# A change to a kernel

A Trainium2 kernel in raw Bass. Each change is traced through the code before it is run; then its result is given, and at the end why.

## The inputs

From the reference program:

~~~python
D_MODEL = 1024
BATCH = 1
SEQ = 1024
DEPTH = 1
DEC_BATCH = 8
DEC_SEQ = 1
PAST_LEN = 8192
PAGE_SIZE = 128
D_CONV = D_MODEL // 2
CONV_W = 31
D_GMLP = D_MODEL // 2
GMLP_HEADS = 8
GMLP_HEAD_DIM = D_GMLP // GMLP_HEADS
CHUNK = 128
IN_W = 2 * D_CONV + 2 * D_GMLP + 2 * D_MODEL
PEER_HEADS = 8
N_KEYS = 128
N_EXPERTS = N_KEYS * N_KEYS
D_KEY = 256
TOPK = 16
PEER_BLOCK = 128
EPS = 1e-6
kernel_name = "hybrid_conv_gmlp_peer_adaln_step"
_drawn_inputs = setup_inputs
def setup_inputs(seed: int = 0) -> dict:
    key = jax.random.key(seed)
    ks = jax.random.split(key, 32)
    def nrm(k, shape, scale):
        return scale * jax.random.normal(k, shape, jnp.float32)
    L = DEPTH
    return {
        "x_prompt": nrm(ks[0], (BATCH, SEQ, D_MODEL), 1.0),
        "x_sample": nrm(ks[1], (DEC_BATCH, DEC_SEQ, D_MODEL), 1.0),
        "state_conv": nrm(ks[2], (DEPTH, DEC_BATCH, CONV_W - 1, D_CONV), 0.5),
        "c_prompt": nrm(ks[3], (BATCH, D_MODEL), 1.0),
        "c_sample": nrm(ks[4], (DEC_BATCH, D_MODEL), 1.0),
        "w_ada": nrm(ks[5], (L, D_MODEL, 6 * D_MODEL), 0.5 * D_MODEL ** -0.5),
        "b_ada": nrm(ks[6], (L, 6 * D_MODEL), 0.02),
        "g_mix": 1.0 + nrm(ks[7], (L, D_MODEL), 0.05),
        "w_in": nrm(ks[8], (L, D_MODEL, IN_W), D_MODEL ** -0.5),
        "w_dw": nrm(ks[9], (L, CONV_W, D_CONV), CONV_W ** -0.5),
        "b_dw": nrm(ks[10], (L, D_CONV), 0.02),
        "g_cn": 1.0 + nrm(ks[11], (L, D_CONV), 0.05),
        "b_cn": nrm(ks[12], (L, D_CONV), 0.02),
        "w_conv_out": nrm(ks[13], (L, D_CONV, D_MODEL), D_CONV ** -0.5),
        "g_v": 1.0 + nrm(ks[14], (L, D_GMLP), 0.05),
        "b_v": nrm(ks[15], (L, D_GMLP), 0.02),
        "w_s": nrm(ks[16], (L, GMLP_HEADS, CHUNK, CHUNK), CHUNK ** -0.5),
        "b_s": 1.0 + nrm(ks[17], (L, GMLP_HEADS, CHUNK), 0.1),
        "w_gmlp_out": nrm(ks[18], (L, D_GMLP, D_MODEL), D_GMLP ** -0.5),
        "w_out": nrm(ks[19], (L, D_MODEL, D_MODEL), D_MODEL ** -0.5),
        "g_ffn": 1.0 + nrm(ks[20], (L, D_MODEL), 0.05),
        "w_q": nrm(ks[21], (L, D_MODEL, PEER_HEADS * D_KEY), D_MODEL ** -0.5),
        "k1": nrm(ks[22], (L, N_KEYS, D_KEY // 2), (D_KEY // 2) ** -0.5),
        "k2": nrm(ks[23], (L, N_KEYS, D_KEY // 2), (D_KEY // 2) ** -0.5),
        "u_tab": nrm(ks[24], (L, N_EXPERTS, D_MODEL), D_MODEL ** -0.5),
        "v_tab": nrm(ks[25], (L, N_EXPERTS, D_MODEL), (PEER_HEADS * TOPK) ** -0.5),
        "g_final": 1.0 + nrm(ks[26], (D_MODEL,), 0.05),
    }
def setup_inputs(seed=0):
    import zlib
    import numpy as np
    out = dict(_drawn_inputs(seed))
    spreads = {}
    factors = {'b_dw': 8.0,
     'g_cn': 8.0,
     'b_cn': 8.0,
     'b_v': 2.855,
     'b_s': 3.538,
     'g_ffn': 8.0,
     'w_q': 4.125,
     'k1': 4.097,
     'k2': 4.193,
     'u_tab': 4.589,
     'v_tab': 4.108}
    for name, (base, spread) in spreads.items():
        noise = np.random.default_rng([zlib.crc32(name.encode()), seed]).standard_normal(out[name].shape)
        drawn = base * np.exp(spread * noise) if base else spread * noise
        out[name] = __import__('jax').numpy.asarray(drawn.astype(out[name].dtype))
    for name, factor in factors.items():
        out[name] = (out[name] * factor).astype(out[name].dtype)
    return out
~~~

## The kernel

This version passes the check below. Parts that the changes do not touch are left out, as marked.

~~~python
from contextlib import ExitStack
import numpy as np
import concourse.bass as bass
from concourse import mybir
D = 1024
NP = 1024
NS = 8
NT = NP + NS
P = 128
KC = D // P
DC = 512
CC = DC // P
W = 31
NB = NP // P
NBT = NB + 1
H = 8
HD = 64
NCH = 2 * H
TOP = 16
NKEY = 128
EPS = 1e-6
ROWS = [16, 8, 5, 4, 3, 2, 2, 2] + [1] * 8
NC = sum(ROWS)
LOW = -3.0e38
NSLOT = H * TOP
RING = 5
RING_1 = RING + 8
PIECE = 1024
STARTS = [0, 2, 5]
NB1 = STARTS[-1]
NBL = NBT - NB1
SB = NBL - 1
GT = (NBL - 1) * P + NS
NBG = max(b - a for a, b in zip(STARTS, STARTS[1:]))
NBM = max(NBG, NBL)
GX = max(NBG * P, GT)
AW = max(NBG, NBL - 1) * P + W - 1
ROWS_1, ROWS_2 = 8, 10
LAST = len(STARTS)
QUAD = 32
NQ = P // QUAD
PAIRS = NSLOT * P // (2 * P)
HALF = PAIRS // 2
SPAIRS = NS // 2
NPAIRS = NB * PAIRS + SPAIRS
SAMPLE_AT = (NB - 1) * PAIRS
ROUTE_PIECES = 10
NORM_STEP = 2
WIDE_AT = NB1 * PAIRS
PE_BASE, DVE_BASE = 1.6, 3.0
ROUTE_LOADS = [1.6, 1.6, 3.9, 3.6, 5.5, 5.5, 5.5, 8.4, 0.7, 3.5]
class Group:
    def to(self, name, n):
        return self.S[name], self.base.get(name, 0) + n
def totals(g):
    nb, ng = g.nb, g.ng
    out = {}
    for names, n in (("sum_sq xs_ready xT_mm nT_done", 2 * nb), ("mean_sq root", 2),
                     ("gate_mm lin_mm sig_a a_done u_mm u_done", CC * ng), ("sig_y y_done", CC),
                     ("v_mm v_stat v_root v_done sg_mm sg_done t2b_mm n2_done sm_diff sm_exp routes", nb),
                     ("conv", CC * W), ("gb_mm ob_mm sig_b mb_done ga_mm oa_mm sig_g m_done", KC * ng),
                     ("mean_mm sq_act var_mm std_act", ng), ("yc yn_done gt_mm gt_done tables", 1),
                     ("wo_mm x1_done", 4 * nb), ("q_mm", NCH * ng), ("q_done s_mm s_done", NCH)):
        out |= dict.fromkeys(names.split(), n)
    return out
def gap(n):
    for _ in range(n):
        yield
def place(at):
    if SAMPLE_AT <= at < SAMPLE_AT + SPAIRS:
        return None, 0, at - SAMPLE_AT
    at -= SPAIRS if at >= SAMPLE_AT else 0
    return at // PAIRS, at % PAIRS // HALF, at % HALF
def half_start(h):
    return HALF * h + (SPAIRS if h >= 2 * (NB - 1) else 0)
def buffer_plan():
    plan, uses, newest = [], [0] * ROWS_2, [None] * ROWS_2
    for at in range(NPAIRS):
        tiles = []
        for _ in range(2):
            free = range(ROWS_1 if at < WIDE_AT else ROWS_2)
            r = min(free, key=lambda i: -1 if newest[i] is None else newest[i])
            tiles.append((r, uses[r], newest[r]))
            uses[r] += 1
            newest[r] = at
        plan.append(tiles)
    return plan
PLAN = buffer_plan()
def build(nc, t):
    f32, u32 = mybir.dt.float32, mybir.dt.uint32
    ALU, ACT, AX = mybir.AluOpType, mybir.ActivationFunctionType, mybir.AxisListType
    ctx = ExitStack()
    with ctx:
        def sb(name, shape, dt=f32):
            return ctx.enter_context(nc.sbuf_tensor(name, shape, dt))
        def part(area, at, *shape):
            names = "abc"[:len(shape)]
            spec = "p (%s) -> p %s" % (" ".join(names), " ".join(names))
            return area[:, at:at + int(np.prod(shape))].rearrange(spec, **dict(zip(names, shape)))
# ... lines 100 to 103 left out
        squares = part(big, 6 * 2 * D, KC * GX // D, D)
        more_rows = sb("more_rows", [P, (ROWS_1 - 6) * 2 * D]) if ROWS_1 > 6 else None
        tables_at = 2 * NBG * H * NC
        mbuf_size = max(KC * GX, tables_at + NBG * H * TOP + H * NC, NBL * H * TOP + H * NC + 2 * TOP * NC)
# ... lines 108 to 146 left out
        gate = sb("gate", [P, 4, NQ, QUAD])
        gate_n = sb("gate_n", [P, NSLOT])
        sigc = gate[:, 0, :, :].rearrange("p a b -> p (a b)")[:, 0:KC * (1 + NS)].rearrange("p (k n) -> p k n", k=KC)
        wd = sb("wd", [P, 8, QUAD])
        mask = sb("mask", [P, QUAD])
# ... lines 152 to 154 left out
        eye8 = sb("eye8", [P, NS, NS])
# ... lines 156 to 172 left out
        gel = sb("gel", [P, 8])
        idxs = sb("idxs", [P, NS], u32)
        gsT = keys[:, 1, 0:NS]
        sT = keys[:, 0, 0:64].rearrange("p (a b) -> p a b", a=2)
        wmask = keys[:, 0, 64:64 + NS * NS].rearrange("p (a b) -> p a b", a=NS)
        def row(r):
            if r < 6:
                return big[:, r * 2 * D:(r + 1) * 2 * D]
            if r < ROWS_1:
                return more_rows[:, (r - 6) * 2 * D:(r - 5) * 2 * D]
            if r < 8:
                return big[:, (12 + 2 * (r - ROWS_1)) * D:(14 + 2 * (r - ROWS_1)) * D]
            return w1[:, 0:2 * D] if r == 8 else arena[:, 0:2 * D]
        ps = ctx.enter_context(nc.psum_tensor("ps", [P, 8, 512], f32))
        def bank2(b):
            return ps[:, b:b + 2, :].rearrange("p b n -> p (b n)")
        def pair(i):
            return 2 + 2 * (i % 3)
# ... lines 191 to 194 left out
        S = {n: ctx.enter_context(nc.semaphore(n)) for n in group_names}
        S |= {f"{n}{g}": ctx.enter_context(nc.semaphore(f"{n}{g}")) for n in ("x_in", "out_x1") for g in range(1, LAST + 1)}
        for n in """c_in small_in gfin_in consts masked sigmoid_c silu ada_mm ada_row adaT_mm mod_done
# ... lines 198 to 200 left out
            S[n] = ctx.enter_context(nc.semaphore(n))
        s_piece = [ctx.enter_context(nc.semaphore(f"piece{i}")) for i in range(RING_1)]
        s_row = [ctx.enter_context(nc.semaphore(f"rows{i}")) for i in range(ROWS_2)]
        def width(b):
            return P if b < NB else NS
# ... lines 206 to 225 left out
        GROUPS = []
# ... lines 227 to 231 left out
        before = {g.n: GROUPS[g.n - 2] for g in GROUPS[1:]}
        def group_of(b):
            return GROUPS[max(i for i in range(LAST) if STARTS[i] <= b)]
        def cols(b):
            i = b - group_of(b).blocks[0]
            return slice(i * P, i * P + width(b))
        w_in, pieces, first_piece = t["w_in"], [], {}
        ada_piece = []
        def half_pieces(kind, src, i, done, count):
            for rows in range(2):
                pieces.append((kind, src, 2 * i + rows, done, count))
        def ada_pieces(lo, hi):
            for i in range(lo, hi):
                ada_piece.append(len(pieces))
                half_pieces("ada", t["w_ada"], i, S["ada_mm"], i + 1)
# ... lines 247 to 270 left out
        def piece(n):
            k = KC if pieces[n][0] in ("in", "wq") else KC // 2
            return home(n).rearrange("p (k n) -> p k n", k=k)
        def rows_of(n, c):
            return piece(n + c // (KC // 2))[:, c % (KC // 2), :]
# ... lines 276 to 283 left out
        def home(n):
            slot = slot_of[n]
            if slot < RING:
                return wring[:, slot * PIECE:(slot + 1) * PIECE]
            if slot < RING + 4:
                return big[:, (8 + slot - RING) * D:(9 + slot - RING) * D]
            return xr[:, slot - RING - 4, :]
        def norm_loads(g):
            yield from [(0.1, 0.1)] * (g.nb + 7)
            yield from [(1.5, 2.0)] * (2 * g.nb)
# ... lines 294 to 326 left out
        def later_turns(g):
            return [(g, turn) for turn in range(1, g.nb)]
# ... lines 329 to 373 left out
        def x1_again(b):
            return homes[b]
        gfin = homes[NBT]
        finals = list(range(NB - 1)) + [NB, NB - 1]
        SMALL_IN = 16 * (4 + CC + 2 * H + 2)
        block = ctx.enter_context(nc.Block())
        @block.sync
        def _(sp):
# ... lines 382 to 385 left out
            def load(n):
                kind, src, col, _, _ = pieces[n]
                if user_ahead[n] is not None:
                    done, count = pieces[user_ahead[n]][3:]
                    sp.wait_ge(done, count)
                sp.dma_start(home(n), src[col]).then_inc(s_piece[slot_of[n]], 16)
# ... lines 392 to 399 left out
            for h in range(H):
                at = slice(HD * (h % 2), HD * (h % 2) + HD)
                sp.dma_start(bs[at, h // 2, :], t["b_s"][h:h + 1, :].broadcast_to([HD, P])).then_inc(S["small_in"], 16)
                sp.dma_start(w00[at, h // 2:h // 2 + 1], t["w_s00"][h:h + 1, :].broadcast_to([HD, 1])
                             ).then_inc(S["small_in"], 16)
            for i, name in enumerate(("g_v", "b_v")):
                sp.dma_start(rowv[:, i, :], t[name].broadcast_to([P, DC])).then_inc(S["small_in"], 16)
            def spill(g):
                sp.wait_ge(*g.to("x1_done", 4 * g.nb))
                for b in g.blocks:
                    w = width(b)
                    sp.dma_start(t["x1_rows"][b * P:b * P + w, :], g.xn[0:w, b - g.blocks[0], :]).then_inc(g.S["out_x1"], 16)
            def with_spill(n, g):
                load(n)
                if pieces[n][0] == "wq" and pieces[n][2] == 3:
                    spill(g)
            def bring_x(g):
                for b in g.blocks:
                    sp.dma_start(xn1[:, b, :], t["x"][b * P:(b + 1) * P, :]).then_inc(g.S["x_in"], 16)
# ... lines 419 to 451 left out
            sp.wait_ge(S["out_hist"], 16 * (1 + CC))
            sp.wait_ge(*GL.to("routes", GL.nb))
            for g in GROUPS:
                sp.wait_ge(*g.to("out_x1", 16 * g.nb))
            for b in range(NBT):
                w = width(b)
                sp.dma_start(x1_again(b)[0:w, :], t["x1_rows"][b * P:b * P + w, :]).then_inc(S["x1_back"], 16)
            sp.dma_start(gfin, t["g_final"].broadcast_to([P, D])).then_inc(S["gfin_in"], 16)
            for n, b in enumerate(finals):
                w = width(b)
# ... lines 462 to 465 left out
        def _(pe):
            mmul = nc.tensor.matmul
            def arrived(n):
                pe.wait_ge(s_piece[slot_of[n]], 16 * (turn_of[n] + 1))
            def ada_turn(n):
                pe.wait_ge(S["ada_row"], n + 1)
                for j in range(2):
                    at = (2 * n + j) * (1 + NS)
                    mm = mmul(ps[:, 1, at:at + 1 + NS], mod_rows[:, (2 * n + j) * P:(2 * n + j + 1) * P],
                              mask[:, 0:1 + NS], start=True, stop=True)
                mm.then_inc(S["adaT_mm"], 1)
# ... lines 477 to 494 left out
            def front(g):
                s, tg, ng, nb = g.S, g.tg, g.ng, g.nb
                n = first_piece[g.n]
                def tiles(n, col, gi, out, done, src=nT, k=KC):
                    for c in range(k):
                        mm = mmul(out, piece(n)[:, c, col:col + P], src[:, c, gi * tg:(gi + 1) * tg],
                                  start=(c == 0), stop=(c == k - 1))
                        if c == k - 1:
                            mm.then_inc(done, 1)
                        if c % 4 == 3:
                            yield
                def norm(turn):
                    yield from gap(nb + 8)
                    for i, b in enumerate(g.blocks):
                        w = width(b)
                        pe.wait_ge(*g.to("xs_ready", turn * nb + i + 1))
                        if i >= 3:
                            pe.wait_ge(*g.to("nT_done", turn * nb + i - 2))
                        for c in range(KC):
                            mm = nc.tensor.transpose(bank2(pair(i))[:, c * P:c * P + w], xs[0:w, i % 2, c * P:(c + 1) * P],
                                                     ident[0:w, 0:w])
                        mm.then_inc(s["xT_mm"], 1)
                        yield from gap(2)
# ... lines 518 to 660 left out
                for ch in range(NCH + 3):
# ... lines 662 to 669 left out
                    if ch >= 2 and ch - 2 < NCH:
# ... lines 671 to 674 left out
                        for i in range(g.nf):
                            mm = mmul(ps[:, 6 + k % 2, i * P:(i + 1) * P], qbuf[:, k % 2, i * P:(i + 1) * P],
                                      keys[:, k % 2, :], start=True, stop=True)
                        mm.then_inc(s["s_mm"], 1)
                    yield
                yield from gap(4)
                if g.n == LAST:
                    pe.wait_ge(*g.to("q_done", NCH))
                    for ch in range(NCH):
                        mm = mmul(ps[0:NS, 2 + ch // 4, (ch % 4) * P:(ch % 4 + 1) * P], qs[:, ch, :], keys[:, ch % 2, :],
                                  start=True, stop=True)
                    mm.then_inc(S["qs_mm"], 1)
                    pe.wait_ge(*g.to("s_done", NCH))
                    for c in range(KC):
                        mm = nc.tensor.transpose(bank2(6)[0:NS, c * P:(c + 1) * P], mod[:, 5 * KC + c, 1:1 + NS], ident[:])
                    mm.then_inc(s["gt_mm"], 1)
                yield from gap(36)
            for _ in front(G1):
                pass
            def value(at):
                b, half, m = place(at)
                rows = [row(tile[0]) for tile in PLAN[at]]
                pe.wait_ge(S["weights"], at + 1)
                if b is None:
                    if m == 0:
                        pe.wait_ge(S["acc_read"], 2 * (NB - 1) - 1)
                    for k in (2 * m, 2 * m + 1):
                        for h in range(2):
                            mm = mmul(ps[QUAD * h:QUAD * h + NS, 0, :], wmask[:, k, :],
                                      rows[k % 2][:, D + 512 * h:D + 512 * (h + 1)],
                                      start=(k == 0), stop=(k == NS - 1))
                else:
                    if m == 0 and at == half_start(2 * (NB - 1)):
                        pe.wait_ge(S["acc_read"], 2 * (NB - 1) + 1)
                    elif m == 0 and 2 * b + half >= 2:
                        pe.wait_ge(S["acc_read"], 2 * b + half - 1)
                    for h in range(2):
                        for jj in range(2):
                            j = 2 * h + jj
                            mm = mmul(ps[QUAD * j:QUAD * (j + 1), half, :], wd[:, 2 * (at % 4) + jj, :],
                                      rows[jj][:, D + 512 * h:D + 512 * (h + 1)],
                                      start=(m == 0), stop=(m == HALF - 1))
                mm.then_inc(S["rows_used"], 1)
            def sample_x(k):
                if k >= 3:
                    pe.wait_ge(S["dots"], SAMPLE_AT + (k - 3) // 2 + 1)
                for half in range(2):
                    mm = mmul(ps[:, pair(k) + half, :], ident[0:NS, k:k + 1].broadcast_to([NS, P]),
                              xn2[0:NS, SB, 512 * half:512 * (half + 1)], start=True, stop=True)
                mm.then_inc(S["xb_mm"], 1)
            made = [0]
            def begin(at):
                b, _, m = place(at)
                if b is None:
                    while made[0] < min(NS, max(3, 2 * m + 2)):
                        sample_x(made[0])
                        made[0] += 1
            beside_peer(begin, value, {g.n: front(g) for g in GROUPS[1:]}, lambda at: None, share=0.5)
        @block.scalar
        def _(act_):
            ac = nc.scalar.activation
            k_ = [0]
            act_.wait_ge(S["c_in"], 64)
            ac(sigc, cT[:, :, 0:1 + NS], ACT.Sigmoid).then_inc(S["sigmoid_c"], 1)
            def ada_rows(lo, hi):
                for i in range(lo, hi):
                    act_.wait_ge(S["ada_mm"], i + 1)
                    ac(mod_rows[:, i * 256:(i + 1) * 256], ps[:, 7 * (i % 2), 0:256], ACT.Copy
                       ).then_inc(S["ada_row"], 1)
            def replicate(h, c):
                b, half = h // 2, h % 2
                j, q = 2 * half + c // NQ, c % NQ
                if c == 0:
                    g = group_of(b)
                    act_.wait_ge(*g.to("n2_done", b - g.blocks[0] + 1))
                    if h >= 2:
                        act_.wait_ge(S["dots"], half_start(h - 2) + HALF)
                xn = xn1[:, b, :] if b < NB1 else xn2[:, b - NB1, :]
                made = ac(xr[QUAD * q:QUAD * (q + 1), j, :], xn[QUAD * j:QUAD * (j + 1), :], ACT.Copy)
                if c == 7:
                    made.then_inc(S["xr_ready"], 1)
            def front(g):
                s, tg, ng, nb = g.S, g.tg, g.ng, g.nb
                if g.n >= 2:
                    yield from gap(2)
                def norm(turn):
                    for i, b in enumerate(g.blocks):
                        w = width(b)
                        x = (x_first if g.n == LAST and turn == 0 else g.xn)[0:w, i, :]
                        n_sq = KC * GX // D
                        out = squares[0:w, i % n_sq, :]
# ... lines 766 to 770 left out
                        if i >= n_sq:
                            act_.wait_ge(*g.to("sum_sq", turn * nb + i - n_sq + 1))
                        ac(out, x, ACT.Square, accum_out=stat[0:w, 0, b:b + 1]).then_inc(s["sum_sq"], 1)
                        yield
                    yield from gap(2)
                    act_.wait_ge(*g.to("mean_sq", turn + 1))
                    lo, hi = g.blocks[0], g.blocks[-1] + 1
                    ac(stat[:, 1, lo:hi], stat[:, 0, lo:hi], ACT.Sqrt).then_inc(s["root"], 1)
                    if g.n == 1 and turn == 0:
                        ada_rows(0, 8)
# ... lines 781 to 786 left out
                for i in range(CC * ng):
# ... lines 788 to 793 left out
                    k_[0] += 1
                    ac(sig[:, i % 2, 0:tg], ps[:, pair(i), 0:tg], ACT.Tanh, scale=0.5).then_inc(S["act_chain"], 1)
                    act_.wait_ge(S["act_chain"], k_[0])
                    ac(sig[:, i % 2, 0:tg], sig[:, i % 2, 0:tg], ACT.Copy, scale=0.5, bias=0.5).then_inc(s["sig_a"], 1)
                    yield
                yield from gap(5)
                if g.n >= 2:
                    act_.wait_ge(*before[g.n].to("routes", before[g.n].nb))
                for i in range(CC * ng):
                    c, gi = i // ng, i % ng
                    yield
                    act_.wait_ge(*g.to("u_mm", i + 1))
                    ac(uT[:, c, gi * tg:(gi + 1) * tg], ps[:, 2 + i % 6, 0:tg], ACT.Copy).then_inc(s["u_done"], 1)
                    yield
                yield from gap(5)
                for i in range(nb + 2):
                    yield
                    if i >= 2:
                        b = g.blocks[i - 2]
                        w = width(b)
                        act_.wait_ge(*g.to("v_stat", i - 1))
                        ac(vroot[0:w, b:b + 1], mv[0:w, b, 1:2], ACT.Sqrt, bias=eps[0:w, :]).then_inc(s["v_root"], 1)
                    yield from gap(3)
                if g.n == 1:
                    ada_rows(8, 16)
                yield from gap(4 + 2 * nb + 5)
                def gates(gate_sem, sig_sem, done):
                    for i in range(KC * ng):
                        yield from gap(2)
                        act_.wait_ge(*g.to(gate_sem, i + 1))
                        if i >= 2:
                            act_.wait_ge(*g.to(done, i - 1))
                        ac(sig[:, i % 2, 0:tg], ps[:, pair(i), 0:tg], ACT.Tanh, scale=0.5).then_inc(s[sig_sem], 1)
                        yield
                    yield from gap(5)
# ... lines 829 to 835 left out
                for gi in range(ng):
                    at = slice(gi * tg, (gi + 1) * tg)
                    ac(ysq[:, :, at], yT[:, :, at], ACT.Square).then_inc(s["sq_act"], 1)
                    yield
                yield from gap(3)
                act_.wait_ge(*g.to("var_mm", ng))
                for gi in range(ng):
                    ac(rbc[:, gi * tg:(gi + 1) * tg], ps[:, 4 + gi, 0:tg], ACT.Sqrt, bias=eps[:]).then_inc(s["std_act"], 1)
                yield from gap(4)
                act_.wait_ge(*g.to("yn_done", 1))
# ... lines 846 to 857 left out
                elif g.n == LAST:
                    act_.wait_ge(*g.to("v_done", nb))
                    act_.wait_ge(*g.to("sg_done", nb))
                    ac(gts, bank2(6)[0:NS, :], ACT.Copy, scale=0.5)
                ac(g.gt1, bank2(2), ACT.Copy, scale=0.5).then_inc(s["gt_done"], 1)
                yield from gap(2)
                yield from gap(8 * nb + 3)
                yield from norm(1)
                yield from gap(5)
                for i, b in enumerate(g.blocks):
# ... lines 868 to 870 left out
                    if i == 0:
                        act_.wait_ge(*g.to("out_x1", 16 * nb))
                    ac(g.xn[0:w, i, :], bank2(pair(i))[0:w, :], ACT.Copy).then_inc(s["n2_done"], 1)
                    yield
                yield from gap(3)
# ... lines 876 to 892 left out
                if g.n == LAST:
                    act_.wait_ge(*g.to("gt_mm", 2))
                    act_.wait_ge(*g.to("x1_done", 4 * nb))
                    ac(gts, bank2(6)[0:NS, :], ACT.Copy).then_inc(s["gt_done"], 1)
                yield from gap(11 + 8 * ng if g.n == LAST else 11)
                next(g.numerators)
                yield from gap(5)
            def numerators(g):
                for turn, i in enumerate(g.order):
                    act_.wait_ge(*g.to("sm_diff", turn + 1))
                    ac(gate_n[:], gate_n[:], ACT.Exp).then_inc(g.S["sm_exp"], 1)
                    yield
            for g in GROUPS:
                g.numerators = numerators(g)
            for _ in front(G1):
                pass
            def gelu(at):
                c = 2 * (at % 4)
                if at >= 4:
                    act_.wait_ge(S["rows_used"], at - 3)
                act_.wait_ge(S["dots"], at + 1)
                if place(at)[0] is None:
                    last = ac(gel[:, c:c + 2], act[:, c:c + 2], ACT.Gelu)
                else:
                    for jj in range(2):
                        last = ac(wd[:, c + jj, :], mask[:], ACT.Gelu, scale=act[:, c + jj:c + jj + 1])
                last.then_inc(S["gelu"], 1)
            def square(n):
                b = finals[n]
                w = width(b)
                act_.wait_ge(S["x2_done"], n + 1)
                if n >= 2:
                    act_.wait_ge(S["fin_sq"], n - 1)
                ac(part(w2, 0, 2, D)[0:w, n % 2, :], x1_again(b)[0:w, :], ACT.Square, accum_out=stat[0:w, 0, n:n + 1]
                   ).then_inc(S["fin_sq"], 1)
            def root(turn, lo, hi):
                act_.wait_ge(S["fin_ms"], turn)
                ac(stat[:, 1, lo:hi], stat[:, 0, lo:hi], ACT.Sqrt).then_inc(S["fin_root"], 1)
            exps = {route_pieces[first + 6]: g for g, _, first in routing}
            copies = {half_start(h - 1) + 20 + c: (h, c) for h in range(2, 2 * NB) for c in range(8)}
            last_block = half_start(2 * (NB - 1))
            def extra(at):
                if at in exps:
                    next(exps[at].numerators)
                if at in copies:
                    replicate(*copies[at])
                n, rest = divmod(at - last_block - 1, NORM_STEP)
                if rest == 0 and 3 <= n < NB + 3:
                    square(n - 3)
                if rest == 0 and n == NB + 4:
                    root(1, 0, NB)
# ... lines 944 to 947 left out
        def _(pool):
# ... lines 949 to 954 left out
            gp.iota(iota[:], [[1, NC]], base=0, channel_multiplier=0, allow_small_or_imprecise_dtypes=True)
            gp.memset(eye8[:], 0.0).then_inc(S["pool_chain"], 1)
            pool.wait_ge(S["pool_chain"], 1)
            gp.affine_select(out=eye8[:], in_=eye8[:], compare_op=ALU.not_equal, fill=1.0, base=0,
# ... lines 959 to 962 left out
            gp.affine_select(out=wsT, in_=wsT, compare_op=ALU.is_ge, fill=0.0, base=0,
                             pattern=[[0, H], [1, P]], channel_multiplier=-1).then_inc(S["masked"], 1)
            def fetch(r, index):
                gp.indirect_dma_start(row(r), None, t["experts"],
                                      bass.IndirectOffsetOnAxis(ap=index, axis=0)).then_inc(s_row[r], 16)
            for at in range(NPAIRS):
                b, half, m = place(at)
# ... lines 970 to 973 left out
                elif m == 0 and half == 0 and b > 0:
                    g = group_of(b)
                    pool.wait_ge(*g.to("routes", b - g.blocks[0] + 1 if b < NB - 1 else g.nb))
                if at == WIDE_AT:
                    pool.wait_ge(*GL.to("q_mm", NCH * GL.ng))
# ... lines 979 to 981 left out
                for jj in range(2):
                    r, _, earlier = PLAN[at][jj]
                    if earlier is not None:
                        pool.wait_ge(S["rows_used"], earlier + 1)
                    if b is None:
                        fetch(r, idxs[:, 2 * m + jj:2 * m + jj + 1])
# ... lines 988 to 990 left out
        def _(dve):
            v = nc.vector
            k_ = [0]
            def link(ins):
                k_[0] += 1
                ins.then_inc(S["dve_chain"], 1)
                dve.wait_ge(S["dve_chain"], k_[0])
            def rsqrt(lo, hi):
                sq_, root_, out, tmp = (stat[:, i, lo:hi] for i in range(4))
                link(v.reciprocal(out, root_))
                link(v.tensor_tensor(tmp, out, out, ALU.mult))
                link(v.tensor_tensor(tmp, tmp, sq_, ALU.mult))
                link(v.tensor_scalar(tmp, tmp, -0.5, 1.5, ALU.mult, ALU.add))
                link(v.tensor_tensor(out, out, tmp, ALU.mult))
# ... lines 1005 to 1009 left out
            def modulation(lo, hi, turn):
                dve.wait_ge(S["adaT_mm"], hi // 2)
                link(v.tensor_tensor(mod[:, lo:hi, :],
                                     ps[:, 1, lo * (1 + NS):hi * (1 + NS)].rearrange("p (k n) -> p k n", n=1 + NS),
                                     bada[:, lo:hi].unsqueeze(2).broadcast_to([P, hi - lo, 1 + NS]), ALU.add))
                sc, gg, kk = ((scale1, gmix, 1), (scale2, gffn, 4))[turn]
                v.scalar_tensor_tensor(out=sc[:], in0=mod[:, kk * KC:(kk + 1) * KC, :], scalar=1.0,
                                       in1=gg[:].unsqueeze(2).broadcast_to([P, KC, 1 + NS]),
                                       op0=ALU.add, op1=ALU.mult).then_inc(S["mod_done"], 1)
                dve.wait_ge(S["mod_done"], turn + 1)
            def front(g):
# ... lines 1021 to 1026 left out
                    def scaled(i):
                        w = width(g.blocks[i])
                        if i >= 2:
                            dve.wait_ge(*g.to("xT_mm", turn * nb + i - 1))
                        x = x_first if g.n == LAST and turn == 0 else g.xn
                        v.tensor_scalar(xs[0:w, i % 2, :], x[0:w, i, :], stat[0:w, 2, lo + i:lo + i + 1], None, ALU.mult
                                        ).then_inc(s["xs_ready"], 1)
# ... lines 1034 to 1096 left out
                def conv(count):
                    for n in range(taps[0], min(taps[0] + count, CC * W)):
                        kk, c = n // CC, n % CC
                        y = yT[:, c, 0:g.np]
                        if kk == 0:
                            ins = v.tensor_scalar(y, aT[:, c, 0:g.np], wdw[:, c, 0:1], cvec[:, 0, c:c + 1], ALU.mult, ALU.add)
                        else:
                            dve.wait_ge(*g.to("conv", before_ + n - CC + 1))
                            ins = v.scalar_tensor_tensor(out=y, in0=aT[:, c, kk:kk + g.np], scalar=wdw[:, c, kk:kk + 1],
                                                         in1=y, op0=ALU.mult, op1=ALU.add)
                        ins.then_inc(s["conv"], 1)
                        taps[0] += 1
                def conv_gap(n):
                    for _ in range(n):
                        conv(taps_per_step[g.n])
                        yield
# ... lines 1113 to 1157 left out
                if g.n >= 2:
                    dve.wait_ge(*before[g.n].to("routes", before[g.n].nb))
                    dve.wait_ge(*before[g.n].to("wo_mm", 4 * before[g.n].nb))
                for i in range(KC * ng):
# ... lines 1162 to 1194 left out
                def add_m(i):
                    j, gi = i // ng, i % ng
                    m = mT[:, j, gi * tg:(gi + 1) * tg]
                    dve.wait_ge(S["dve_chain"], chain_at[i])
                    v.tensor_tensor(m, m, prod[:, i % 2, 0:tg], ALU.add).then_inc(s["m_done"], 1)
# ... lines 1200 to 1239 left out
                def top16(scores, out, w, reps):
                    def at(x, o, half):
                        return x[0:w, o[0], o[1], 8 * half:8 * half + 8]
                    for sc, o in zip(scores, out):
# ... lines 1244 to 1288 left out
                    def first(x):
                        return x[:, :, 0, a:a + 1].broadcast_to([P, nb * H, n_]) if a < 8 else x[:, :, 0, 8:16]
                    def second(x):
                        return x[:, :, 1, 0:n_] if a < 8 else x[:, :, 1, 0:1].broadcast_to([P, nb * H, n_])
# ... lines 1293 to 1302 left out
            def to_quads(out, slots):
                by_quad = slots.rearrange("p (m s) -> p s m", s=NQ)
                for j in range(NQ):
                    for q in range(NQ):
                        last = v.tensor_copy(out[QUAD * q:QUAD * (q + 1), j, :], by_quad[QUAD * j:QUAD * (j + 1), q, :])
                return last
            def route(g, turn):
# ... lines 1310 to 1331 left out
                link(v.tensor_copy(smx[:, 0:H], best[:, :, 0]))
                v.tensor_tensor(best, best, smx[:, 0:H].unsqueeze(2).broadcast_to([P, H, TOP]), ALU.subtract
                                ).then_inc(s["sm_diff"], 1)
                yield
                for hp in range(4):
                    p_ = g.posf[:, i * H + 2 * hp:i * H + 2 * hp + 2, :]
                    c_ = g.cid[:, i * H + 2 * hp:i * H + 2 * hp + 2, :]
                    link(v.tensor_tensor(g.eq.rearrange("p h k n -> p (h k) n"),
                                         p_.rearrange("p h k -> p (h k)").unsqueeze(2).broadcast_to([P, 2 * TOP, NC]),
                                         iota[:].unsqueeze(1).broadcast_to([P, 2 * TOP, NC]), ALU.is_equal))
                    link(v.tensor_tensor(g.eq, g.eq, c_.unsqueeze(2).broadcast_to([P, 2, TOP, NC]), ALU.mult))
                    at = slice(2 * hp * TOP, (2 * hp + 2) * TOP)
                    link(v.tensor_reduce(eid_s[:, at].rearrange("p (h k) -> p h k", k=TOP), g.eq, AX.X, ALU.add))
                    if b == 0:
                        to_quads(eid[:, 0, :, 8 * hp:8 * hp + 8], eid_s[:, at]).then_inc(S["first_ids"], 1)
                    elif b < NB and hp == 3:
                        if b >= 4:
                            dve.wait_ge(S["rows_used"], PAIRS * (b - 3))
                        link(to_quads(eid[:, b % 4, :, :], eid_s[:]))
                    yield
                dve.wait_ge(*g.to("sm_exp", turn + 1))
                link(v.tensor_reduce(smx[:, 0:H], best, AX.X, ALU.add))
                link(v.reciprocal(smx[:, 0:H], smx[:, 0:H]))
                yield
                last = v.tensor_tensor(best, best, smx[:, 0:H].unsqueeze(2).broadcast_to([P, H, TOP]), ALU.mult)
                if b < NB:
                    link(last)
                    last = to_quads(gate[:, b % 4, :, :], gate_n[:])
                last.then_inc(s["routes"], 1)
                dve.wait_ge(*g.to("routes", turn + 1))
                yield
            for _ in front(G1):
                pass
            def dots(at):
                b, half, m = place(at)
                if b is not None and m == 0:
                    dve.wait_ge(S["xr_ready"], 2 * b + half + 1)
                for jj in range(2):
                    r, turn, _ = PLAN[at][jj]
                    x = xr[:, 2 * half + jj, :]
                    dve.wait_ge(s_row[r], 16 * (turn + 1))
                    if b is None:
                        dve.wait_ge(S["xb_mm"], 2 * m + jj + 1)
                        x = bank2(pair(2 * m + jj))
                    c = 2 * (at % 4) + jj
                    last = v.scalar_tensor_tensor(out=row(r)[:, 0:D], in0=row(r)[:, 0:D], scalar=1.0, in1=x,
                                                  op0=ALU.mult, op1=ALU.mult, accum_out=act[:, c:c + 1])
                last.then_inc(S["dots"], 1)
            def weigh(at):
                b, half, m = place(at)
                dve.wait_ge(S["gelu"], at + 1)
                c = 2 * (at % 4)
                if b is None:
                    for jj in range(2):
                        k = 2 * m + jj
                        last = v.tensor_scalar(wmask[:, k, :], eye8[:, k, :], gel[:, c + jj:c + jj + 1], gsT[:, k:k + 1],
                                               ALU.mult, ALU.mult)
                else:
                    last = v.tensor_tensor(wd[:, c:c + 2, :], wd[:, c:c + 2, :],
                                           gate[:, b % 4, 2 * half:2 * half + 2, m:m + 1].broadcast_to([P, 2, QUAD]), ALU.mult)
                last.then_inc(S["weights"], 1)
            ends = [half_start(h) + HALF - 1 for h in range(2 * NB)]
            ends.insert(2 * (NB - 1), SAMPLE_AT + SPAIRS - 1)
            def take_acc(n):
                dve.wait_ge(S["rows_used"], ends[n] + 1)
                for h in range(2):
                    part_ = slice(512 * h, 512 * (h + 1))
                    if n == 2 * (NB - 1):
                        out, acc, by = xn2[0:NS, SB, part_], ps[QUAD * h:QUAD * h + NS, 0, :], gts[:, part_]
                    else:
                        b, half = (n - (n > 2 * (NB - 1))) // 2, (n - (n > 2 * (NB - 1))) % 2
                        at = slice(2 * QUAD * half, 2 * QUAD * (half + 1))
                        by_half = slice(2 * QUAD * h, 2 * QUAD * (h + 1))
                        out = (xn1[at, b, part_] if b < NB1 else xn2[at, b - NB1, part_])
                        acc, by = ps[by_half, half, :], gt2[by_half, part_]
                    last = v.tensor_tensor(out, acc, by, ALU.mult)
                last.then_inc(S["acc_read"], 1)
            def x2(n):
                b = finals[n]
                w = width(b)
                xn = xn1[:, b, :] if b < NB1 else xn2[:, b - NB1, :]
                v.tensor_tensor(x1_again(b)[0:w, :], x1_again(b)[0:w, :], xn[0:w, :], ALU.add).then_inc(S["x2_done"], 1)
            def mean_squares(turn, lo, hi):
                dve.wait_ge(S["fin_sq"], hi)
                v.tensor_scalar(stat[:, 0, lo:hi], stat[:, 0, lo:hi], 1.0 / D, EPS, ALU.mult, ALU.add
                                ).then_inc(S["fin_ms"], 1)
            def y(n):
                b = finals[n]
                w = width(b)
                v.scalar_tensor_tensor(out=x1_again(b)[0:w, :], in0=x1_again(b)[0:w, :], scalar=stat[0:w, 2, n:n + 1],
                                       in1=gfin[0:w, :], op0=ALU.mult, op1=ALU.mult).then_inc(S["y_ready"], 1)
            def early_norm():
                dve.wait_ge(S["x1_back"], 16 * NBT)
                dve.wait_ge(S["gfin_in"], 16)
                yield from gap(3)
                dve.wait_ge(S["acc_read"], 2 * NB - 1)
                for n in range(NB):
                    x2(n)
# ... lines 1430 to 1439 left out
            def to_slots():
                for r in range(4):
                    at = slice(32 * r, 32 * r + 32)
                    v.transpose(sT[at, 0, :], eid_s[0:32, at])
                    last = v.transpose(sT[at, 1, :], gate_n[0:32, at])
                link(last)
                link(v.tensor_copy(gsT[:], sT[:, 1, 0:NS]))
                v.tensor_copy(idxs[:], sT[:, 0, 0:NS]).then_inc(S["idxs_ready"], 1)
                dve.wait_ge(S["idxs_ready"], 1)
                yield
            def later_routes():
                for g, turn, _ in routing:
                    yield from route(g, turn)
                    if g.blocks[g.order[turn]] == NB:
                        yield from to_slots()
            routes, norms = later_routes(), early_norm()
            def extra(at):
                if at in route_pieces:
                    next(routes, None)
                if at - 2 in ends:
                    take_acc(ends.index(at - 2))
                if at >= half_start(2 * (NB - 1)) and (at - half_start(2 * (NB - 1))) % NORM_STEP == 0:
                    next(norms, None)
            dve.wait_ge(S["mask_made"], 1)
            beside_peer(dots, weigh, {g.n: front(g) for g in GROUPS[1:]}, extra)
            take_acc(2 * NB)
            dve.wait_ge(S["acc_read"], 2 * NB + 1)
            x2(NB)
            mean_squares(2, NB, NBT)
# ... lines 1469 to 1471 left out
def kernel(**inputs):
# ... lines 1473 to 1475 left out
    def cm(v):
        return v.reshape(-1, P).T
    def by_piece(v, width):
        k, n = v.shape[0] // P, v.shape[1] // width
        return v.reshape(k, P, n, width).transpose(2, 1, 0, 3).reshape(n, P, k * width)
    def by_half_piece(v, width):
        k, n = v.shape[0] // P // 2, v.shape[1] // width
        return v.reshape(2, k, P, n, width).transpose(3, 0, 2, 1, 4).reshape(2 * n, P, k * width)
# ... lines 1484 to 1517 left out
    for name, v in ins.items():
        v = np.ascontiguousarray(v)
        arrays[f"in_{name}"] = v
        t[name] = nc.dram_tensor(f"in_{name}", v.shape, mybir.dt.from_np(v.dtype), kind="ExternalInput").ap()
    for name, shape in outs.items():
        t[name] = nc.dram_tensor(name, shape, mybir.dt.float32, kind="ExternalOutput").ap()
    for name, shape in scratch.items():
        t[name] = nc.dram_tensor(name, shape, mybir.dt.float32, kind="Internal").ap()
# ... lines 1526 to 1532 left out
~~~

## The check

Each version is built for the chip and then run in the instruction-level simulator with its race detector on. The run must end, and the outputs must be finite and agree with the reference within bounds. A version can fail by a data race, a semaphore race, a deadlock, NaN or inf, wrong values, a read of memory that it has not written, or a refusal by the build. The simulator fills memory that was never written with NaN and refuses most reads of bytes that still belong to an earlier tile.

## Change 1, to the kernel above

~~~diff
--- before.py
+++ after.py
@@ -77,12 +77,12 @@
     plan, uses, newest = [], [0] * ROWS_2, [None] * ROWS_2
     for at in range(NPAIRS):
         tiles = []
-        for _ in range(2):
+        for jj in range(2):
             free = range(ROWS_1 if at < WIDE_AT else ROWS_2)
             r = min(free, key=lambda i: -1 if newest[i] is None else newest[i])
             tiles.append((r, uses[r], newest[r]))
             uses[r] += 1
-            newest[r] = at
+            newest[r] = 2 * at + jj
         plan.append(tiles)
     return plan
 PLAN = buffer_plan()
@@ -693,31 +693,29 @@
                 pass
             def value(at):
                 b, half, m = place(at)
-                rows = [row(tile[0]) for tile in PLAN[at]]
-                pe.wait_ge(S["weights"], at + 1)
-                if b is None:
-                    if m == 0:
-                        pe.wait_ge(S["acc_read"], 2 * (NB - 1) - 1)
-                    for k in (2 * m, 2 * m + 1):
-                        for h in range(2):
-                            mm = mmul(ps[QUAD * h:QUAD * h + NS, 0, :], wmask[:, k, :],
-                                      rows[k % 2][:, D + 512 * h:D + 512 * (h + 1)],
+                if b is None and m == 0:
+                    pe.wait_ge(S["acc_read"], 2 * (NB - 1) - 1)
+                elif m == 0 and at == half_start(2 * (NB - 1)):
+                    pe.wait_ge(S["acc_read"], 2 * (NB - 1) + 1)
+                elif m == 0 and 2 * b + half >= 2:
+                    pe.wait_ge(S["acc_read"], 2 * b + half - 1)
+                for jj in range(2):
+                    values = row(PLAN[at][jj][0])[:, D:2 * D]
+                    pe.wait_ge(S["weights"], 2 * at + jj + 1)
+                    for h in range(2):
+                        at_h = slice(512 * h, 512 * (h + 1))
+                        if b is None:
+                            k = 2 * m + jj
+                            mm = mmul(ps[QUAD * h:QUAD * h + NS, 0, :], wmask[:, k, :], values[:, at_h],
                                       start=(k == 0), stop=(k == NS - 1))
-                else:
-                    if m == 0 and at == half_start(2 * (NB - 1)):
-                        pe.wait_ge(S["acc_read"], 2 * (NB - 1) + 1)
-                    elif m == 0 and 2 * b + half >= 2:
-                        pe.wait_ge(S["acc_read"], 2 * b + half - 1)
-                    for h in range(2):
-                        for jj in range(2):
+                        else:
                             j = 2 * h + jj
-                            mm = mmul(ps[QUAD * j:QUAD * (j + 1), half, :], wd[:, 2 * (at % 4) + jj, :],
-                                      rows[jj][:, D + 512 * h:D + 512 * (h + 1)],
+                            mm = mmul(ps[QUAD * j:QUAD * (j + 1), half, :], wd[:, 2 * (at % 4) + jj, :], values[:, at_h],
                                       start=(m == 0), stop=(m == HALF - 1))
-                mm.then_inc(S["rows_used"], 1)
+                    mm.then_inc(S["rows_used"], 1)
             def sample_x(k):
                 if k >= 3:
-                    pe.wait_ge(S["dots"], SAMPLE_AT + (k - 3) // 2 + 1)
+                    pe.wait_ge(S["dots"], 2 * SAMPLE_AT + k - 2)
                 for half in range(2):
                     mm = mmul(ps[:, pair(k) + half, :], ident[0:NS, k:k + 1].broadcast_to([NS, P]),
                               xn2[0:NS, SB, 512 * half:512 * (half + 1)], start=True, stop=True)
@@ -748,7 +746,7 @@
                     g = group_of(b)
                     act_.wait_ge(*g.to("n2_done", b - g.blocks[0] + 1))
                     if h >= 2:
-                        act_.wait_ge(S["dots"], half_start(h - 2) + HALF)
+                        act_.wait_ge(S["dots"], 2 * (half_start(h - 2) + HALF))
                 xn = xn1[:, b, :] if b < NB1 else xn2[:, b - NB1, :]
                 made = ac(xr[QUAD * q:QUAD * (q + 1), j, :], xn[QUAD * j:QUAD * (j + 1), :], ACT.Copy)
                 if c == 7:
@@ -907,16 +905,24 @@
             for _ in front(G1):
                 pass
             def gelu(at):
+                b, half, m = place(at)
                 c = 2 * (at % 4)
-                if at >= 4:
-                    act_.wait_ge(S["rows_used"], at - 3)
-                act_.wait_ge(S["dots"], at + 1)
-                if place(at)[0] is None:
-                    last = ac(gel[:, c:c + 2], act[:, c:c + 2], ACT.Gelu)
-                else:
-                    for jj in range(2):
-                        last = ac(wd[:, c + jj, :], mask[:], ACT.Gelu, scale=act[:, c + jj:c + jj + 1])
-                last.then_inc(S["gelu"], 1)
+                for jj in range(2):
+                    if at >= 4 and b is None:
+                        act_.wait_ge(S["rows_used"], 2 * (at - 3))
+                    elif at >= 4:
+                        act_.wait_ge(S["rows_used"], 2 * (at - 4) + jj + 1)
+                    act_.wait_ge(S["dots"], 2 * at + jj + 1)
+                    if b is None:
+                        ac(gel[:, c + jj:c + jj + 1], act[:, c + jj:c + jj + 1], ACT.Gelu).then_inc(S["gelu"], 1)
+                    else:
+                        if m == 0 and jj == 0 and half == 0:
+                            g = group_of(b)
+                            act_.wait_ge(*g.to("routes", g.order.index(b - g.blocks[0]) + 1))
+                        ac(wd[:, c + jj, :], mask[:], ACT.Gelu, scale=act[:, c + jj:c + jj + 1]).then_inc(S["gelu"], 1)
+                        act_.wait_ge(S["gelu"], 2 * at + jj + 1)
+                        ac(wd[:, c + jj, :], wd[:, c + jj, :], ACT.Copy,
+                           scale=gate[:, b % 4, 2 * half + jj, m:m + 1]).then_inc(S["weights"], 1)
             def square(n):
                 b = finals[n]
                 w = width(b)
@@ -1346,7 +1352,7 @@
                         to_quads(eid[:, 0, :, 8 * hp:8 * hp + 8], eid_s[:, at]).then_inc(S["first_ids"], 1)
                     elif b < NB and hp == 3:
                         if b >= 4:
-                            dve.wait_ge(S["rows_used"], PAIRS * (b - 3))
+                            dve.wait_ge(S["rows_used"], 2 * PAIRS * (b - 3))
                         link(to_quads(eid[:, b % 4, :, :], eid_s[:]))
                     yield
                 dve.wait_ge(*g.to("sm_exp", turn + 1))
@@ -1374,26 +1380,20 @@
                         dve.wait_ge(S["xb_mm"], 2 * m + jj + 1)
                         x = bank2(pair(2 * m + jj))
                     c = 2 * (at % 4) + jj
-                    last = v.scalar_tensor_tensor(out=row(r)[:, 0:D], in0=row(r)[:, 0:D], scalar=1.0, in1=x,
-                                                  op0=ALU.mult, op1=ALU.mult, accum_out=act[:, c:c + 1])
-                last.then_inc(S["dots"], 1)
+                    v.scalar_tensor_tensor(out=row(r)[:, 0:D], in0=row(r)[:, 0:D], scalar=1.0, in1=x,
+                                           op0=ALU.mult, op1=ALU.mult, accum_out=act[:, c:c + 1]).then_inc(S["dots"], 1)
             def weigh(at):
-                b, half, m = place(at)
-                dve.wait_ge(S["gelu"], at + 1)
-                c = 2 * (at % 4)
-                if b is None:
+                if place(at)[0] is None:
+                    c = 2 * (at % 4)
                     for jj in range(2):
-                        k = 2 * m + jj
-                        last = v.tensor_scalar(wmask[:, k, :], eye8[:, k, :], gel[:, c + jj:c + jj + 1], gsT[:, k:k + 1],
-                                               ALU.mult, ALU.mult)
-                else:
-                    last = v.tensor_tensor(wd[:, c:c + 2, :], wd[:, c:c + 2, :],
-                                           gate[:, b % 4, 2 * half:2 * half + 2, m:m + 1].broadcast_to([P, 2, QUAD]), ALU.mult)
-                last.then_inc(S["weights"], 1)
+                        k = 2 * place(at)[2] + jj
+                        dve.wait_ge(S["gelu"], 2 * at + jj + 1)
+                        v.tensor_scalar(wmask[:, k, :], eye8[:, k, :], gel[:, c + jj:c + jj + 1], gsT[:, k:k + 1],
+                                        ALU.mult, ALU.mult).then_inc(S["weights"], 1)
             ends = [half_start(h) + HALF - 1 for h in range(2 * NB)]
             ends.insert(2 * (NB - 1), SAMPLE_AT + SPAIRS - 1)
             def take_acc(n):
-                dve.wait_ge(S["rows_used"], ends[n] + 1)
+                dve.wait_ge(S["rows_used"], 2 * (ends[n] + 1))
                 for h in range(2):
                     part_ = slice(512 * h, 512 * (h + 1))
                     if n == 2 * (NB - 1):
~~~

### Trace

1. Hunks in order.
 - `buffer_plan`: `newest[r]` becomes a tile number, `2 * at + jj`. It feeds Pool's wait on `rows_used`.
 - `value` (PE): per tile, `weights` is awaited at 2*at+jj+1 and `rows_used` incremented. Banks 0 and 1, `wd`, `wmask`.
 - `sample_x`: `dots` threshold rescaled.
 - `replicate`: `dots` threshold doubled.
 - `gelu` (ACT): per tile waits on `rows_used` and `dots`, then a Gelu. For prompt tiles, a second ACTIVATE with `scale=gate[...]` increments `weights`; a `routes` wait is new.
 - `route`: `rows_used` threshold doubled.
 - `dots` (DVE): one increment per tile.
 - `weigh` (DVE): the prompt branch and its `dve.wait_ge(S["gelu"], at + 1)` disappear; the sample branch stays, per tile.
 - `take_acc`: threshold doubled.

2. The plan. PAIRS = 128*128/256 = 64, HALF = 32, SPAIRS = 4, NPAIRS = 516, SAMPLE_AT = 448, WIDE_AT = 5*64 = 320. With eight rows, tile n takes row n%8 and its earlier user is n-8. For at=4, jj=0, `earlier` = 0, so Pool waits for `rows_used` >= 1, which is PE's increment after tile 0. For at=4, jj=1 the wait is for 2. The new units agree.
 At at=320 rows 8 and 9 have `newest` None and are picked. At at=321 the oldest rows are those of pair 316, five pairs back. From there on reuse runs five pairs behind.

3. `value`. Could `2 * b` meet b None? With b None and m=0 the first branch is taken; with m>0 both `elif` tests stop at `m == 0`. No error. For a prompt pair, jj=0 writes quadrants 0 and 2, jj=1 writes quadrants 1 and 3. Each quadrant's chain starts at m=0 and ends at m=31. The Trainium skill's PSUM page has `first_mm` clear bits per bank and quadrant, so the new loop order clears no other chain. In the sample branch k=0 starts quadrants 0 and 1, each its own chain.

4. Thresholds. `sample_x(k)` needs the dot of sample k-3: 2*448+(k-3)+1 = 2*448+k-2, as written. `replicate` asks for all 2*(half_start(h-2)+32) dots. `take_acc` asks for 2*(ends[n]+1) tiles, all of the half. `route` for b=4 asks for 128, all of block 0. These match.

5. The second ACTIVATE. Does it read `wd` before the Gelu has landed? `act_.wait_ge(S["gelu"], 2 * at + jj + 1)` stands between them, which also covers the skill's warning about same-engine dependence. Its scale is a [P,1] fp32 SBUF operand, a form the skill's ScalarE page allows. In-place Copy on 32 columns is legal.
 Who wrote `gate[:, b % 4]`? `to_quads(gate...)` carries the `routes` increment at turn+1, and `g.order.index(...)+1` names that turn. Overwriting by block b+4 comes after the same route's wait on `rows_used` >= 128*(b+1) in terms of the older block b; PE reached that count only after ACT's `weights` increments. Ordered.

6. `wd` reuse. `gelu(at)` writes slot c+jj after `rows_used` >= 2*(at-4)+jj+1, so PE has finished reading tile (at-4, jj). For sample pairs the wait is 2*(at-3), covering all of pair at-4. That is ordered.

7. `act` reuse. `dots(at)` writes `act[:, c:c + 1]` with c = 2*(at%4)+jj through `accum_out`; ACT reads the same column in `gelu(at)`. The next write is by `dots(at+4)`. What holds that write back? Formerly `weigh` waited on `gelu` on the DVE queue for each pair. That wait is gone for prompt tiles, so the remaining waits in `dots` are `s_row`, `xr_ready` at m=0, and `xb_mm` for samples.
 - Narrow phase, at=100: the row of tile (100,jj) was last used by (96,jj). Its fetch waits for `rows_used` >= 2*96+jj+1, hence PE's matmul, hence `weights`, hence ACT's Gelu of (96,jj), the reader of this column. The chain closes.
 - Wide phase, at=320: the rows are 8 and 9 with `earlier` None. Pool's previous fetches, for pair 319, waited on pair 315. The printed `q_mm` wait orders nothing about pair 316's gelu. Column 2*(320%4) = 0 belongs to 316 too (316%4 = 0).
 - Middle of the wide phase, at=400: the row was last used by (395,jj). The fetch needs `rows_used` >= 2*395+jj+1. Column 0 (400%4 = 0) was last written for pair 396, and ACT's `ac(wd[:, c + jj, :], mask[:], ACT.Gelu, scale=act[...])` for 396 reads it. PE finishing tile 395 says nothing about 396.

8. Do other DVE waits close this gap? In the loop, `take_acc` fires only two pairs after an entry of `ends`. `sm_exp` in a route could stand after earlier gelus on ACT, but only at route pieces. `xr_ready` is awaited only at m=0. In the middle of a half in the last block (say pairs 460 to 475), none of the printed waits applies. DVE may be up to five pairs ahead of PE, with row buffers filled, while the statistic column has depth four. The write by DVE and the read by ACT are unordered.

9. Two engines on `weights`. ACT raises it for prompt tiles and DVE for samples. Entering the samples, DVE waits for the Gelu of pair 448, issued on ACT's FIFO after the last prompt Copy. Leaving them, ACT at pair 452 waits for `rows_used` >= 2*448+jj+1, which does not include `weigh(451)`, and for `dots` of 452. If `beside_peer` issues `dots(452)` before `weigh(451)`, ACT's increment can satisfy PE's wait for a weight of pair 451. `beside_peer` is left out, so the lag is not known. This possible semaphore race lies about 130 pairs after the gap of step 7.

10. Deadlock. DVE no longer stalls on `gelu` for prompt tiles, which only loosens it. ACT's new `routes` wait depends on a route whose ids Pool itself needs; no printed line closes a cycle.

11. Weighing. The certain finding is the lost ordering on `act`: the eight-row plan restores it through the fetches, and the ten-row plan from pair 320 does not. It comes before the possible mixing of `weights` increments near pair 452. The forecast is a data race between DVE's `accum_out` write and ACT's scale read of the same `act` column.

Verdict before the run: it fails with a data race (chance of passing: 7 in 100).

### Result

The version failed with a data race.

~~~text
RaceCondition: Single-core race (core 0)
WRITE(act) without proper synchronization with prior op READ(act) which is Activation instruction #1598, but this WRITE is only synchronized with Activation instructions through #1597.
Prior Instruction I-10523 : ACT Activation wait:S[dots]>=633 out=[dt.float32@wd_set:[[256, 128], [1, 32]]] in=[dt.float32@mask_set:[[32, 128], [1, 32]], 0, dt.float32@act_set:[[8, 128], [1, 1]], 0] func=ActivationFunctionType.Gelu  update:S[gelu]++1
Current Instruction I-21516 : DVE TensorScalarPtr wait:S[rows8]>=16 out=[dt.float32@w1_set:[[3072, 128], [1, 1024]], dt.float32@act_set:[[8, 128], [1, 1]]] in=[dt.float32@w1_set:[[3072, 128], [1, 1024]], 1, dt.float32@xr_set:[[4096, 128], [1, 1024]]] op0=AluOpType.mult reverse0=False op1=AluOpType.mult reverse1=False apply_transpose=False is_tensor_scalar_addr=False is_scalar_tensor_tensor=True is_tensor_tensor_scan=False negate_second_output=False  update:S[dots]++1
~~~

## Trying a fix

Step 7 found it: `dots>=633` is the Gelu of tile (316, 0), and `rows8>=16` is the first use of row 8, in `dots(320)`; both use `act` column 0. `dots` must await `gelu` four pairs back. Step 9's `weights` mixing at pair 452 is mended too.

~~~diff
--- before.py
+++ after.py
@@ -920,4 +920,6 @@
                             g = group_of(b)
                             act_.wait_ge(*g.to("routes", g.order.index(b - g.blocks[0]) + 1))
+                            if at == SAMPLE_AT + SPAIRS:
+                                act_.wait_ge(S["weights"], 2 * at)
                         ac(wd[:, c + jj, :], mask[:], ACT.Gelu, scale=act[:, c + jj:c + jj + 1]).then_inc(S["gelu"], 1)
                         act_.wait_ge(S["gelu"], 2 * at + jj + 1)
@@ -1376,4 +1378,6 @@
                     r, turn, _ = PLAN[at][jj]
                     x = xr[:, 2 * half + jj, :]
+                    if at >= 4:
+                        dve.wait_ge(S["gelu"], 2 * (at - 4) + jj + 1)
                     dve.wait_ge(s_row[r], 16 * (turn + 1))
                     if b is None:
~~~

The `gelu` count 2*(at-4)+jj+1 names the last reader of exactly the column that `dots` overwrites. ACT's wait for 904 `weights` puts every sample increment before prompt tile 904. The risk is a cycle if `weigh(451)` came after `dots(456)`; the passing kernel needed `weigh(at-4)` before `dots(at)`, so that is unlikely. What else the removed DVE wait ordered in left-out lines is the remaining doubt. Chance of passing: 83 in 100.

The patched version passed the check.

The run confirms that the `gelu` wait cures the race in the simulator (the patched version was not run on a chip). It costs DVE part of its freedom to run ahead of ACT. The `weights` wait was never tested alone, so the run does not show that it was needed: "mended too" treats step 9's possibility as settled, and the forecast's order of `weigh` and `dots` rests on the left-out `beside_peer`.

## Why change 1 failed

A write must be ordered after the earlier read of the same bytes; the message states the rule, and the overview page of the Trainium skill calls such unsynchronised access a real hazard. Before the change, `weigh` waited for `gelu` on DVE's own queue, likely ahead of the overwriting `dots` in the left-out `beside_peer`. On a chip, a lagging Gelu could take a later pair's dot as its scale (not run).

The trace in hindsight. The forecast of the verdict was right, and by the real cause; step 7 decided it. Step 8's claim about pairs 460 to 475 leans on `early_norm`, partly left out, and is not needed for the result.

Step 9's doubt rests on `beside_peer`, left out, and no message showed it. In the patched version ACT waits at pair 452 for 904 increments of `weights`, which include both of `weigh(451)`. That orders the two incrementers there, but does not show that they were unordered before.

To carry over. When a change drops a wait, list every buffer whose reuse that wait also ordered, and compare its depth with each phase of the ring that now carries the order, the first use of newly added slots included.
